# A change to a kernel

A Trainium2 kernel in raw Bass for eight cores. Each change is traced through the code before it is run; then its result is given, and at the end why.

## The inputs

From the reference program:

~~~python
D_MODEL = 1024
BATCH = 16
SEQ = 2048
DEPTH = 2
EPS = 1e-6
POOL_WINDOWS = (2, 4, 8, 16)
POOL_GROUPS = 4
POOL_DH = D_MODEL // 8
POOL_WIDTH = POOL_GROUPS * POOL_DH
CONV_WIDTH = D_MODEL // 2
CONV_K = 3
AB_IN = POOL_WIDTH + 3 * CONV_WIDTH
AB_OUT = POOL_WIDTH + CONV_WIDTH
SGU_CHUNK = 128
SGU_GROUPS = 4
SGU_DH = D_MODEL // 8
SGU_WIDTH = SGU_GROUPS * SGU_DH
SB_HEADS = 8
SB_DH = 64
SB_WIDTH = SB_HEADS * SB_DH
SB_BLOCK = 128
CD_IN = 2 * SGU_WIDTH + 3 * SB_WIDTH
CD_OUT = SGU_WIDTH + SB_WIDTH
D_FF = 4 * D_MODEL
N_AB = (DEPTH + 1) // 2
N_CD = DEPTH // 2
kernel_name = 'hybrid_pool_conv_sgu_stickbreak_trunk'
def setup_inputs(seed: int = 0) -> dict:
    key = jax.random.key(seed)
    ks = jax.random.split(key, 20)
    nrm = jax.random.normal
    f32 = jnp.float32
    res_scale = 1.0 / math.sqrt(2 * DEPTH)
    return {
        'x': nrm(ks[0], (BATCH, SEQ, D_MODEL), f32),
        'mix_norm_g': 1.0 + 0.01 * nrm(ks[1], (DEPTH, D_MODEL), f32),
        'mlp_norm_g': 1.0 + 0.01 * nrm(ks[2], (DEPTH, D_MODEL), f32),
        'ab_w_in': nrm(ks[3], (N_AB, D_MODEL, AB_IN), f32) * D_MODEL ** -0.5,
        'pool_w': nrm(ks[4], (N_AB, POOL_GROUPS, POOL_DH, POOL_DH), f32) * POOL_DH ** -0.5,
        'pool_scale': 1.0 + 0.02 * nrm(ks[5], (N_AB, POOL_GROUPS, POOL_DH), f32),
        'conv_w': nrm(ks[6], (N_AB, CONV_K, CONV_WIDTH), f32) * CONV_K ** -0.5,
        'conv_b': 0.01 * nrm(ks[7], (N_AB, CONV_WIDTH), f32),
        'ab_w_out': nrm(ks[8], (N_AB, AB_OUT, D_MODEL), f32) * AB_OUT ** -0.5 * res_scale,
        'cd_w_in': nrm(ks[9], (N_CD, D_MODEL, CD_IN), f32) * D_MODEL ** -0.5,
        'sgu_norm_g': 1.0 + 0.01 * nrm(ks[10], (N_CD, SGU_WIDTH), f32),
        'sgu_norm_b': 0.01 * nrm(ks[11], (N_CD, SGU_WIDTH), f32),
        'sgu_w': nrm(ks[12], (N_CD, SGU_GROUPS, SGU_CHUNK, SGU_CHUNK), f32) * SGU_CHUNK ** -0.5,
        'sgu_b': 1.0 + 0.01 * nrm(ks[13], (N_CD, SGU_GROUPS, SGU_CHUNK), f32),
        'cd_w_out': nrm(ks[14], (N_CD, CD_OUT, D_MODEL), f32) * CD_OUT ** -0.5 * res_scale,
        'mlp_w1': nrm(ks[15], (DEPTH, D_MODEL, D_FF), f32) * D_MODEL ** -0.5,
        'mlp_w2': nrm(ks[16], (DEPTH, D_FF, D_MODEL), f32) * D_FF ** -0.5 * res_scale,
        'final_norm_g': 1.0 + 0.01 * nrm(ks[17], (D_MODEL,), f32),
    }
~~~

## The kernel

This version passes the check below. Parts that the changes do not touch are left out, as marked.

~~~python
import contextlib
import numpy as np
import concourse.bass as bass
import concourse.mybir as mybir
from concourse.bass_utils import run_bass_kernel_spmd
F32 = mybir.dt.float32
BF16 = mybir.dt.bfloat16
AF = mybir.ActivationFunctionType
ALU = mybir.AluOpType
NCORES = 8
SEQ = 2048
D = 1024
NSEQ = 2
EPS = 1e-6
NEG = -30000.0
ENGS = ("pe", "act", "dve", "pool", "sp")
# ... lines 17 to 51 left out
    def __init__(self):
        self.w = None
        self.rs = []
class Op:
    __slots__ = ("eng", "fn", "deps", "dma", "dur", "lat", "nbytes", "idx", "late", "start", "end",
                 "sig", "chan", "val", "val2", "vc", "waits", "succ", "npend", "ready", "aset", "boost")
SEMLAT = 0.12
# ... lines 59 to 66 stand in the diff
    def alias(self, new, old):
        pend = []
        for t in old:
            if t.w is not None:
                pend.append(t.w)
            pend.extend(t.rs)
        pend = list(dict.fromkeys(pend))
        for t in new:
            t.rs = t.rs + pend
    def op(self, eng, fn, rd=(), wr=(), dur=0.1, dma=None, nbytes=0, lat=0.0, aset=None, boost=0.0):
        o = Op()
        o.boost = boost
        o.eng = eng
        o.fn = fn
        o.dma = dma
        o.dur = dur
        o.lat = lat
        o.nbytes = nbytes
        o.aset = aset
        o.idx = len(self.ops)
        o.sig = dma is not None
        deps = {}
        for t in rd:
            if t.w is not None:
                deps[t.w] = 1
        for t in wr:
            if t.w is not None:
                deps[t.w] = 1
            for r in t.rs:
                deps[r] = 1
        o.deps = list(deps)
        for t in rd:
            t.rs.append(o)
        for t in wr:
            t.w = o
            t.rs = []
        self.ops.append(o)
        return o
    def order(self):
# ... lines 106 to 120 left out
        for o in reversed(ops):
            extra = o.dur if o.eng == "pe" else o.dur * STRETCH + SLACK
            if o.dma is not None:
                extra += DMA_FIX + 2.0 * o.nbytes / 1e6 / DMA_RATE
            extra += o.lat
# ... lines 126 to 141 left out
        while len(out) < n:
            best = None
            for e in ENGS:
# ... lines 145 to 148 left out
                else:
                    continue
                if best is None or s < best[0]:
# ... lines 152 to 160 left out
            if o.aset is not None and o.aset != aset:
                if aset is not None:
                    d += 1.4
                aset = o.aset
            free[e] = s + d
            end = s + d
            if o.dma is not None:
                dma_free = max(dma_free, s + d + 0.5) + o.nbytes / 1e6 / DMA_RATE
                end = dma_free + DMA_FIX
            end += o.lat
            o.end = end
# ... lines 172 to 177 stand in the diff
                    x.ready = r
                x.npend -= 1
                if x.npend == 0:
                    heap_push(ready[x.eng], (x.ready, x.idx))
        self.seq = out
        return out
    def place_waits(self):
# ... lines 185 to 187 left out
        by = {e: [] for e in ENGS}
        for o in self.seq:
            if o.dma is not None:
                g = gen.get(o.dma, 0) + 1
                gen[o.dma] = g
                o.chan = ("dma", o.dma)
# ... lines 194 to 201 left out
            for d in sorted(o.deps, key=lambda d: -d.end):
                if o.eng == "pe" and d.eng == "pe" and d.dma is None:
                    continue
                if c.get(d.chan, -1) >= d.val:
                    continue
# ... lines 207 to 212 left out
            o.waits = list(best.values())
# ... lines 214 to 216 left out
        self.by = by
        self.dma_keys = list(gen)
        for e in ENGS:
            k = 0
            for o in by[e]:
                if o.dma is None and o.sig:
                    k += 1
                    o.val2 = k
    def prepare(self, nc, st, finals):
        esem = {e: st.enter_context(nc.semaphore("s_" + e)) for e in ENGS}
        dsem = {k: st.enter_context(nc.semaphore("d_%d" % i)) for i, k in enumerate(self.dma_keys)}
        def semval(d):
            if d.dma is not None:
                return dsem[d.dma], 16 * d.val
            return esem[d.eng], d.val2
        def run(name, eng):
            for o in self.by[name]:
# ... lines 234 to 237 left out
                if o.dma is not None:
                    ins.then_inc(dsem[o.dma], 16)
                elif o.sig:
                    ins.then_inc(esem[name], 1)
        def wait_for(eng, d):
            s, v = semval(d)
            eng.wait_ge(s, v)
# ... lines 245 to 251 left out
class GOp:
    __slots__ = ("eng", "fn", "waits", "dma", "chan", "val", "sig", "vc", "idx", "val2")
class GSched:
# ... lines 255 to 259 left out
    def alias(self, new_lts, old_lts):
        pend = []
        for t in old_lts:
            if t.w is not None:
                pend.append(t.w)
            pend.extend(t.rs)
        for t in new_lts:
            t.rs = list(t.rs) + pend
    def op(self, eng, fn, reads=(), writes=(), dma_key=None):
        o = GOp()
        o.eng = eng
        o.fn = fn
        o.dma = dma_key is not None
        o.sig = o.dma
        o.idx = len(self.ops[eng])
        deps = []
        for t in reads:
            if t.w is not None:
                deps.append(t.w)
        for t in writes:
            if t.w is not None:
# ... lines 281 to 283 left out
        waits = []
        for d in deps:
            if (not d.dma) and (not o.dma) and d.eng == "pe" and eng == "pe":
                continue
            if cur.get(d.chan, -1) >= d.val:
                continue
# ... lines 290 to 298 left out
        o.waits = list(best.values())
        if o.dma:
            g = self.dma_gen.get(dma_key, 0) + 1
            self.dma_gen[dma_key] = g
            o.chan = ("dma", dma_key)
# ... lines 304 to 357 left out
def _prep_weights(inp):
# ... lines 359 to 401 left out
    cf = np.concatenate([
        gv, rc.reshape(128, 64),
        np.tile(inp["sgu_norm_g"][0].reshape(1, 512), (128, 1)),
        np.tile(inp["sgu_norm_b"][0].reshape(1, 512), (128, 1)),
        np.tile(inp["sgu_b"][0].reshape(1, 512), (128, 1)),
        np.full((128, 512), -0.5, np.float32),
# ... lines 408 to 419 left out
    sg = np.concatenate([wT, tril], axis=1).astype(np.float32)
    return dict(wblk=wblk, wmov=wmov, cf=cf, cb=cb, sg=sg)
def _prep_new(inp):
    def col(v, n):
        return v.reshape(n, 128).T
    cf = np.zeros((128, 144), np.float32)
# ... lines 426 to 437 left out
    bsb = np.ascontiguousarray(np.broadcast_to(inp["sgu_b"][0].reshape(1, 512), (128, 512))).astype(np.float32)
# ... lines 439 to 445 left out
class GeneralBuilder:
# ... lines 447 to 449 left out
        self.S = GSched(nc)
        self.xT, self.wblk, self.wmov, self.cf_d, self.cb_d, self.sg_d, self.oT = dram
# ... lines 452 to 457 left out
        self.blk_use = 0
        self.bank_rr = 0
    def sb(self, name, shape, dt, off=None):
# ... lines 461 to 463 left out
        nbytes = n * (4 if dt == F32 else 2)
        nbytes = (nbytes + 31) // 32 * 32
# ... lines 466 to 475 left out
        self.xn, _ = self.sb("xn", [128, 8, SEQ], BF16)
        self.mix, _ = self.sb("mix", [128, 8, SEQ], BF16)
        self.wring, _ = self.sb("wring", [128, GRING, 1024], BF16)
        self.cf, _ = self.sb("cfs", [128, 2176], F32)
        self.cb, _ = self.sb("cbs", [128, 1152], BF16)
        self.wmt, _ = self.sb("wmt", [128, 512], BF16)
        self.ms, _ = self.sb("ms", [128, 2, 512], F32)
# ... lines 483 to 519 left out
        self.sgst, o = self.sb("sgst", [128, 1024], F32, off=o)
# ... lines 521 to 577 left out
        self.S.alias([t for t in cur if t not in keep], old)
# ... lines 579 to 623 left out
        S = self.S
# ... lines 625 to 631 left out
    def load_x(self, s):
        for t in range(4):
            for c in range(8):
                ts = slice(t * 512, (t + 1) * 512)
                self.S.op("sp", (lambda c, ts: (lambda e: e.dma_start(
                    out=self.hT[:, c, ts], in_=self.xT[s, c * 128:(c + 1) * 128, ts])))(c, ts),
                          writes=[self.L_h[c][t]], dma_key=("h", c, t))
    def rmsnorm(self, gcol, final_seq=None):
        S = self.S
        hT, ms, cf = self.hT, self.ms, self.cf
# ... lines 642 to 647 left out
        for t in range(4):
# ... lines 649 to 655 left out
            S.op("act", (lambda bi, m: (lambda e: e.activation(out=ms[:, m, :], in_=self.bank_ap(bi), func=AF.Ln,
                                                               scale=1.0 / D, bias=cf[:, 60:61])))(bi, m),
                 reads=[self.L_bank[bi], self.L_cf], writes=[self.L_ms[m]])
            S.op("act", (lambda m: (lambda e: e.activation(out=ms[:, m, :], in_=ms[:, m, :], func=AF.Exp,
                                                           scale=-0.5)))(m),
# ... lines 661 to 687 left out
        S = self.S
# ... lines 689 to 709 left out
    def layer0(self):
        S = self.S
        cf = self.cf
# ... lines 713 to 735 left out
        for i in range(4):
# ... lines 737 to 772 left out
            while d < wdw:
                dst = (PX1, PX2)[k % 2]
# ... lines 775 to 797 left out
    def layer1(self):
        S = self.S
        cf = self.cf
# ... lines 801 to 812 left out
        bsb = cf[:, 1152:1664]
# ... lines 814 to 938 left out
    def att_item(self, a, ln, h, Tq, b, zi, avb):
        S = self.S
# ... lines 941 to 981 left out
        def st2():
            rd = L_q + L_k + [self.L_cb, L_Lp] + ([] if first else [L_Cs])
            S.op("pe", lambda pe: zmm(pe, True), reads=rd, writes=L_z)
# ... lines 985 to 1004 left out
    def build(self, st):
        self.blk_total = self.nseq * NBLK
        self.setup()
        for s in range(self.nseq):
            assert self.blk_use == s * NBLK
            self.load_x(s)
# ... lines 1011 to 1013 left out
        return self.S.prepare(st, final_waits=self.out_ops)
class Builder:
    def __init__(self, wseq=None):
        nc = self.nc = bass.Bass("TRN2", target_bir_lowering=False)
        self.S = Sched()
# ... lines 1019 to 1021 left out
        self.cf_d = nc.dram_tensor("cf", [128, 2176], F32, kind="ExternalInput").ap()
        self.cb_d = nc.dram_tensor("cb", [128, 1152], F32, kind="ExternalInput").ap()
        self.sg_d = nc.dram_tensor("sg", [128, 1024], F32, kind="ExternalInput").ap()
        self.ncf_d = nc.dram_tensor("ncf", [128, 144], F32, kind="ExternalInput").ap()
        self.bsb_d = nc.dram_tensor("bsb", [128, 512], F32, kind="ExternalInput").ap()
        self.ncb_d = nc.dram_tensor("ncb", [128, 1408], F32, kind="ExternalInput").ap()
        self.oT = nc.dram_tensor("oT", [NSEQ, D, SEQ], F32, kind="ExternalOutput").ap()
# ... lines 1029 to 1031 left out
        self.recording = wseq is None
        self.wseq = [] if wseq is None else wseq
        self.blk_next = 0
        self.blk_use = 0
        self.blk_free = 0
        self.rr = {}
        self.finals = []
        self.alloc()
    def sb(self, name, shape, dt, at=None):
# ... lines 1041 to 1043 left out
        nbytes = (n * (2 if dt == BF16 else 4) + 31) // 32 * 32
        if at is None:
            at = self.off
            self.off += nbytes
            assert self.off <= self.lim, (name, self.off)
        return self.nc.alloc_sbuf_tensor_at(name, list(shape), dt, offset=at), at, at + nbytes
    def alloc(self):
        nc = self.nc
        new = self.sb
        self.h = [new("h%d" % s, [128, 2, 8, 512], F32)[0] for s in range(2)]
        xn = [new("xn%d" % s, [128, 2, 8, 512], BF16) for s in range(2)]
        self.xn = [x[0] for x in xn]
        hid = [new("hid%d" % i, [128, 2, 8, 512], BF16) for i in range(2)]
        self.hid = [x[0] for x in hid]
        mx = [new("mix%d" % i, [128, 2, 8, 512], BF16) for i in range(2)]
        self.mx = [x[0] for x in mx]
        self.ring = new("ring", [128, RING, 1024], BF16)[0]
        self.Kh = [new("Kh%d" % s, [128, 4, 256], BF16)[0] for s in range(2)]
        self.Vh = [new("Vh%d" % s, [128, 2, 512], BF16)[0] for s in range(2)]
        self.cf = new("cfs", [128, 144], F32)[0]
        self.R = new("R", [128, 4, 128], F32)[0]
        self.cb = new("cbs", [128, 1408], BF16)[0]
# ... lines 1066 to 1072 stand in the diff
        self.prh = [new("prh%d" % s, [128, 4, 2], F32)[0] for s in range(2)]
        self.pah = [new("pah%d" % s, [128, 4, 16], F32)[0] for s in range(2)]
        self.AT = [new("AT%d" % i, [128, 6, 128], BF16)[0] for i in range(NAT)]
        self.st6 = new("st6", [128, 8, 8], F32)[0]
        at = mx[1][1]
        self.K, _, at = new("K", [128, 4, 1024], BF16, at=at)
        self.V, _, at = new("V", [128, 8, 512], BF16, at=at)
        at = hid[0][1]
        self.XB, _, at = new("XB", [128, 1024], F32, at=at)
        self.PR, _, at = new("PR", [128, 1026], F32, at=at)
        self.Y, _, at = new("Y", [128, 1024], F32, at=at)
        self.PA, _, at = new("PA", [128, 1040], F32, at=at)
        self.X1, _, at = new("X1", [128, 1040], F32, at=at)
        self.X2, _, at = new("X2", [128, 1040], F32, at=at)
# ... lines 1087 to 1093 stand in the diff
        self.stg = [[], []]
        for s in range(2):
            at = xn[s][1]
            for j in range(2):
                self.keep[s][j], _, at = new("keep%d%d" % (s, j), [128, 768], F32, at=at)
                self.C[s][j], _, at = new("C%d%d" % (s, j), [128, 768], F32, at=at)
                self.A[s][j], _, at = new("A%d%d" % (s, j), [128, 768], BF16, at=at)
            assert at <= xn[s][2]
            for j in range(8):
                self.stg[s].append(new("stg%d%d" % (s, j), [128, 512], F32, at=xn[s][1] + j * 2048)[0])
        self.t_h = [[[T() for c in range(8)] for t in range(2)] for s in range(2)]
        self.t_xn = [[[T() for c in range(8)] for t in range(2)] for s in range(2)]
        self.t_hid = [[[T() for c in range(8)] for t in range(2)] for i in range(2)]
        self.t_mx = [[[T() for c in range(8)] for t in range(2)] for i in range(2)]
# ... lines 1108 to 1110 left out
        self.t_cf, self.t_R, self.t_cb, self.t_wmt, self.t_fl, self.t_sg, self.t_ones = T(), T(), T(), T(), T(), T(), T()
        self.t_ms = [T(), T()]
# ... lines 1113 to 1127 left out
    def mx_all(self, i):
        return [x for t in self.t_mx[i] for x in t]
# ... lines 1130 to 1133 left out
    def kv_all(self):
        return [x for a in self.t_K for x in a] + self.t_V
    def att_all(self):
        return self.t_keep + self.t_C + self.t_A
    def bank(self, kind):
        l = BANKS[kind]
        i = self.rr.get(kind, 0)
        self.rr[kind] = i + 1
        return l[i % len(l)]
# ... lines 1143 to 1149 stand in the diff
            src = self.wblk[b] if kind == 0 else self.wmov[b][:, j * 1024:(j + 1) * 1024]
            self.S.op("pool", (lambda slot, src: (lambda e: e.dma_start(out=self.ring[:, slot, :], in_=src)))(slot, src),
                      rd=gate, wr=[self.t_ring[slot]], dur=0.55, dma=("ring", slot), nbytes=230000)
            self.blk_next += 1
    def take(self, key):
        if self.recording:
            self.wseq.append(key)
        self.prefetch()
        assert self.wseq[self.blk_use] == key
        slot = self.blk_use % RING
        self.blk_use += 1
        return slot
    def release(self):
        self.blk_free = self.blk_use
        self.prefetch()
    def mms(self, out, pairs, rd, wr, dur, skip=False):
# ... lines 1166 to 1172 left out
        return self.S.op("pe", fn, rd=rd, wr=wr, dur=dur)
    def acc(self, out, l, r, start, stop, rd, wr, dur=0.22):
        return self.S.op("pe", lambda e: e.matmul(out, lhsT=l, rhs=r, start=start, stop=stop), rd=rd, wr=wr, dur=dur)
    def act(self, out, in_, func, rd, wr, n, aset=None, **kw):
        return self.S.op("act", lambda e: e.activation(out=out, in_=in_, func=func, **kw), rd=rd, wr=wr,
                         dur=0.17 + n * 0.00083, aset=aset)
    def tt(self, eng, out, a, b, op, rd, wr, dur):
        return self.S.op(eng, lambda e: e.tensor_tensor(out=out, in0=a, in1=b, op=op), rd=rd, wr=wr, dur=dur)
    def stt(self, out, a, sc, b, op0, op1, rd, wr, dur=0.8, eng="dve"):
        return self.S.op(eng, lambda e: e.scalar_tensor_tensor(out=out, in0=a, scalar=sc, in1=b, op0=op0, op1=op1),
                         rd=rd, wr=wr, dur=dur)
    def ts(self, eng, out, a, s1, s2, op0, op1, rd, wr, dur):
        kw = {} if op1 is None else {"op1": op1}
        return self.S.op(eng, lambda e: e.tensor_scalar(out=out, in0=a, scalar1=s1, scalar2=s2, op0=op0, **kw),
                         rd=rd, wr=wr, dur=dur)
    def cp(self, eng, out, a, rd, wr, dur):
        return self.S.op(eng, lambda e: e.tensor_copy(out=out, in_=a), rd=rd, wr=wr, dur=dur)
    def proj(self, key, src, t_src, evac, tiles=(0, 1), fine=False):
        slot = self.take(key)
        tr = self.t_ring[slot]
        for t in tiles:
            bi = self.bank("g")
            if fine:
# ... lines 1196 to 1199 left out
                continue
            pairs = [(self.ring[:, slot, k * 128:(k + 1) * 128], src[:, t, k, :]) for k in range(8)]
            self.mms(self.bap(bi), pairs, [tr] + list(t_src[t]), [self.t_bank[bi]], MM8)
            evac(t, bi)
        self.release()
    def setup(self):
        S = self.S
# ... lines 1207 to 1237 stand in the diff
        steps = []
        def squares(q):
            def f():
                r = range(q * 4, q * 4 + 4)
                self.act(xn[:, t, q * 4:q * 4 + 4, :], h[:, t, q * 4:q * 4 + 4, :], AF.Square,
                         [th[c] for c in r], [tx[c] for c in r], 2048)
            return f
        st = {}
        def sums():
            self.tt("dve", xn[:, t, 0:4, :], xn[:, t, 0:4, :], xn[:, t, 4:8, :], ALU.add, tx, tx[0:4], 1.22)
            self.tt("dve", xn[:, t, 0:2, :], xn[:, t, 0:2, :], xn[:, t, 2:4, :], ALU.add, tx[0:4], tx[0:2], 0.69)
            self.tt("dve", xn[:, t, 0, :], xn[:, t, 0, :], xn[:, t, 1, :], ALU.add, tx[0:2], tx[0:1], 0.43)
        def rstd():
            bi = self.bank("n")
            if fine:
                for c in range(8):
                    self.acc(self.bap(bi), self.ones[:], xn[:, t, c, :], c == 0, c == 7, [tx[c], self.t_ones], [self.t_bank[bi]])
            else:
                self.mms(self.bap(bi), [(self.ones[:], xn[:, t, 0, :])], [tx[0], self.t_ones], [self.t_bank[bi]], 0.3)
            m = self.rr.get("ms", 0) % 2
            self.rr["ms"] = m + 1
            st["m"] = m
            self.act(self.ms[m][:], self.bap(bi), AF.Ln, [self.t_bank[bi], self.t_cf], [self.t_ms[m]], 512, aset="ln",
                     scale=1.0 / D, bias=self.cf[:, 60:61])
            self.act(self.ms[m][:], self.ms[m][:], AF.Exp, [self.t_ms[m]], [self.t_ms[m]], 512, aset="ln", scale=-0.5)
        def apply(c0, c1):
            def f():
                m = st["m"]
                for c in range(c0, c1):
                    g = self.cf[:, gcol + c:gcol + c + 1]
                    if final is None:
                        self.stt(xn[:, t, c, :], h[:, t, c, :], g, self.ms[m][:], ALU.mult, ALU.mult,
                                 [th[c], self.t_ms[m], self.t_cf], [tx[c]])
# ... lines 1271 to 1276 stand in the diff
                        self.finals.append(S.op("sp", (lambda dst, j: (lambda e: e.dma_start(out=dst, in_=self.stg[s][j][:])))(dst, j),
# ... lines 1278 to 1284 stand in the diff
    def norm(self, s, gcol, final=None):
        return self.norm_tile(s, 0, gcol, final) + self.norm_tile(s, 1, gcol, final)
    def layer0_in(self, s, p, m, tiles=(0, 1), first=True, last=True):
        S = self.S
        mx, tm = self.mx[m], self.t_mx[m]
        xn, tx = self.xn[s], self.t_xn[s]
        cf = self.cf
        XB, PR, Y, PA, X1, X2, pb = self.XB, self.PR, self.Y, self.PA, self.X1, self.X2, self.pb
        t0 = tiles[0]
        W = 512 * len(tiles)
        fw = W / 1024.0
        fresh = p == 0 and t0 == 0
        more = p == 0 or tiles[-1] == 0
        def begin():
# ... lines 1299 to 1305 stand in the diff
                    bi = self.bank("pool")
                    c = (t - t0) * 512
                    self.mms(self.bap(bi), [(self.cb[:, 128 + g * 128:256 + g * 128], pb[:, c:c + 512])],
                             [self.t_cb, self.t_pb], [self.t_bank[bi]], 0.25)
                    self.act(mx[:, t, g, :], self.bap(bi), AF.Copy, [self.t_bank[bi], self.t_cf], [tm[t][g]], 512,
                             scale=cf[:, 40 + g:41 + g])
            return f
        def xb_step(i):
            def f():
                if i == 0:
                    begin()
                def ev(t, bi):
                    c = (t - t0) * 512
                    self.act(XB[:, c:c + 512], self.bap(bi), AF.Copy, [self.t_bank[bi]], [self.t_XB[t - t0]], 512)
                self.proj((0, 4 * i, 0), xn, tx, ev, tiles, fine=fresh and i == 0)
            return f
        def gc_step(i):
            def f():
                if fresh:
                    S.op("pool", lambda e: e.memset(PR[:, 0:2], 0.0), wr=[self.t_PR], dur=0.1)
                else:
                    self.cp("pool", PR[:, 0:2], self.prh[s][:, i, :], [self.t_prh[s][i]], [self.t_PR], 0.3)
                def ev(t, bi):
                    c = (t - t0) * 512
                    self.tt("dve", PR[:, 2 + c:514 + c], self.bap(bi), XB[:, c:c + 512], ALU.mult,
                            [self.t_bank[bi], self.t_XB[t - t0]], [self.t_PR], 0.69)
                self.proj((0, 4 * i + 1, 0), xn, tx, ev, tiles)
                w0, w1, w2 = (cf[:, 44 + k * 4 + i:45 + k * 4 + i] for k in range(3))
                b = cf[:, 56 + i:57 + i]
                self.act(Y[:, 0:W], PR[:, 2:2 + W], AF.Identity, [self.t_PR, self.t_cf], [self.t_Y], W, scale=w2, bias=b)
                self.stt(Y[:, 0:W], PR[:, 1:1 + W], w1, Y[:, 0:W], ALU.mult, ALU.add, [self.t_PR, self.t_Y, self.t_cf],
                         [self.t_Y], 0.15 + 1.15 * fw)
                self.stt(Y[:, 0:W], PR[:, 0:W], w0, Y[:, 0:W], ALU.mult, ALU.add, [self.t_PR, self.t_Y, self.t_cf],
                         [self.t_Y], 0.15 + 1.15 * fw)
                if more:
                    self.cp("pool", self.prh[s][:, i, :], PR[:, W:W + 2], [self.t_PR], [self.t_prh[s][i]], 0.35)
            return f
        def gb_step(i):
            def f():
                def ev(t, bi):
                    c = (t - t0) * 512
                    self.tt("dve", mx[:, t, 4 + i, :], self.bap(bi), Y[:, c:c + 512], ALU.mult,
                            [self.t_bank[bi], self.t_Y], [tm[t][4 + i]], 0.69)
                self.proj((0, 4 * i + 2, 0), xn, tx, ev, tiles)
                if i > 0:
                    pool_mm(4 - i)()
            return f
        def a_step(i):
            def f():
                g = 3 - i
                wdw = 2 ** (g + 1)
                if fresh:
                    S.op("pool", lambda e: e.memset(PA[:, 0:16], 0.0), wr=[self.t_PA[2]], dur=0.1)
                else:
                    self.cp("pool", PA[:, 0:16], self.pah[s][:, g, :], [self.t_pah[s][g]], [self.t_PA[2]], 0.37)
                def ev(t, bi):
                    c = (t - t0) * 512
                    self.act(PA[:, 16 + c:528 + c], self.bap(bi), AF.Copy, [self.t_bank[bi]], [self.t_PA[t - t0]], 512)
                self.proj((0, 4 * i + 3, 0), xn, tx, ev, tiles)
                tPA = self.t_PA[0:len(tiles)] + [self.t_PA[2]]
                src, tsrc = PA, tPA
                d = 1
                k = 0
                while d < wdw:
                    dst, td = ((X1, self.t_X1), (X2, self.t_X2))[k % 2]
                    k += 1
                    lo = 2 * d
                    self.tt("pool", dst[:, lo:16 + W], src[:, lo:16 + W], src[:, lo - d:16 + W - d], ALU.add, list(tsrc),
                            [td], 0.15 + 1.9 * fw)
                    src, tsrc = dst, [td]
                    d *= 2
                tmp, tt_ = ((X2, self.t_X2), (X1, self.t_X1))[(k - 1) % 2]
                self.stt(pb[:, 0:W], src[:, 16:16 + W], 1.0 / wdw, PA[:, 16:16 + W], ALU.mult, ALU.subtract,
                         list(tsrc) + tPA, [self.t_pb], 0.15 + 1.07 * fw)
                if fresh:
                    self.tt("dve", tmp[:, 16:32], src[:, 16:32], cf[:, 80 + g * 16:96 + g * 16], ALU.mult,
                            list(tsrc) + [self.t_cf], [tt_], 0.16)
                    self.tt("dve", pb[:, 0:16], tmp[:, 16:32], PA[:, 16:32], ALU.subtract, [tt_] + tPA,
                            [self.t_pb], 0.16)
                if more:
                    self.cp("pool", self.pah[s][:, g, :], PA[:, W:W + 16], tPA, [self.t_pah[s][g]], 0.35)
# ... lines 1387 to 1390 left out
        def end():
            pool_mm(0)()
            if last:
                S.alias(self.hid_all(0) + self.hid_all(1), self.conv_all())
        return steps, end
    def resid(self, s, c):
        def ev(t, bi):
            self.tt("dve", self.h[s][:, t, c, :], self.bap(bi), self.h[s][:, t, c, :], ALU.add,
                    [self.t_bank[bi], self.t_h[s][t][c]], [self.t_h[s][t][c]], 0.69)
        return ev
    def out_proj(self, s, l, m):
        base = 16 if l == 0 else 100
        return [(lambda c: (lambda: self.proj((0, base + c, 0), self.mx[m], self.t_mx[m], self.resid(s, c))))(c)
                for c in range(8)]
    def down_tiles(self, s, l, q):
# ... lines 1406 to 1408 left out
        def step(t, c):
            def f():
                if t == 0:
                    slots.append(self.take((0, base + q * 16 + 8 + c, 0)))
                slot = slots[c]
                bi = self.bank("g")
                pairs = [(self.ring[:, slot, k * 128:(k + 1) * 128], hd[:, t, k, :]) for k in range(8)]
                self.mms(self.bap(bi), pairs, [self.t_ring[slot]] + list(td[t]), [self.t_bank[bi]], MM8)
                self.resid(s, c)(t, bi)
                if t == 1:
                    self.blk_free += 1
                    self.prefetch()
            return f
        return [step(0, c) for c in range(8)], [step(1, c) for c in range(8)]
    def mlp(self, s, l):
        base = 24 if l == 0 else 108
        xn, tx = self.xn[s], self.t_xn[s]
        def up(q, j):
            def f():
                hd, td = self.hid[q % 2], self.t_hid[q % 2]
                def ev(t, bi):
                    tb = self.t_bank[bi]
                    self.act(self.bap(bi), self.bap(bi), AF.Relu, [tb], [tb], 450)
                    self.act(hd[:, t, j, :], self.bap(bi), AF.Square, [tb], [td[t][j]], 512)
                self.proj((0, base + q * 16 + j, 0), xn, tx, ev)
            return f
        def down(q, c):
            def f():
                self.proj((0, base + q * 16 + 8 + c, 0), self.hid[q % 2], self.t_hid[q % 2], self.resid(s, c))
# ... lines 1438 to 1442 left out
    def layer1_in(self, s, p):
        S = self.S
        mx, tm = self.mx[0], self.t_mx[0]
        xn, tx = self.xn[s], self.t_xn[s]
        cf = self.cf
# ... lines 1448 to 1450 left out
                def f():
                    if n == 0:
                        for j in range(4):
                            slots.append(self.take((1, which, j)))
                    t = n // 4
                    c0 = (n % 4) * 128
                    bi = self.bank("g")
                    pairs = [(xn[:, t, k, c0:c0 + 128], self.ring[:, slots[k // 2], (k % 2) * 512:(k % 2) * 512 + 512])
                             for k in range(8)]
                    self.mms(self.bap(bi), pairs, [self.t_ring[x] for x in slots] + tx[t], [self.t_bank[bi]], MM8)
                    evac(n, bi)
                    if n == 7:
                        self.release()
# ... lines 1464 to 1487 left out
        def gate(t, g):
            def f():
                bi = self.bank("n")
                tb = self.t_bank[bi]
                ba = self.bap(bi)
                def fn(pe):
                    ins = None
                    for n in range(4):
                        ins = pe.matmul(ba[:, n * 128:(n + 1) * 128], lhsT=self.vnb[:, t * 4 + n, g * 128:(g + 1) * 128],
                                        rhs=self.wmt[:, g * 128:(g + 1) * 128], start=True, stop=True, skip_group_check=True)
                    return ins
                S.op("pe", fn, rd=[self.t_vnb[t * 4 + n] for n in range(4)] + [self.t_wmt], wr=[tb], dur=0.3)
                b3 = ba.rearrange("p (n t) -> p n t", n=4)
                self.stt(b3, b3, cf[:, 61 + g:62 + g], self.R[:, g:g + 1, :].broadcast_to([128, 4, 128]), ALU.mult, ALU.add,
                         [tb, self.t_cf, self.t_R], [tb], 0.75)
                self.tt("dve", mx[:, t, g, :], ba, mx[:, t, g, :], ALU.mult, [tb, tm[t][g]], [tm[t][g]], 0.69)
# ... lines 1504 to 1514 left out
        def last():
            for f in gates:
                f()
            S.alias(self.hid_all(1), self.t_vnb)
        return steps, last
    def attention(self, s, p):
        S = self.S
        mx, tm = self.mx[0], self.t_mx[0]
# ... lines 1523 to 1526 left out
        def begin():
            S.alias(self.att_all(), self.xn_all(s))
            for j in range(2):
                S.op("pool", (lambda j: (lambda e: e.memset(self.A[s][j][:], 0.0)))(j), wr=[self.t_A[j]], dur=0.75)
        def unit(a, t, qb):
            def f():
# ... lines 1533 to 1551 left out
                def fz(pe):
                    ins = None
                    for lo, hi, src in segs:
                        for hh in range(2):
                            hp = slice(hh * 64, hh * 64 + 64)
                            ins = pe.matmul(self.bap(zb[hh])[:, lo:hi], lhsT=mx[hp, t, 4 + a, qb * 128:(qb + 1) * 128],
# ... lines 1558 to 1560 left out
                S.op("pe", fz, rd=rk + [tm[t][4 + a]], wr=zt, dur=0.35)
                z2 = self.ps[zb[0] // 2][:].rearrange("p (b n) -> p b n", b=2)
                k2 = keep[:].rearrange("p (b n) -> p b n", b=2)
                self.act(k2[:, :, c0:384], z2[:, :, c0:384], AF.Sigmoid, zt, [tk], 2 * (384 - c0), aset="sig", scale=-0.125)
                if c0 == 0:
                    S.op("dve", lambda e: e.tensor_tensor_scan(out=C[:, ::-1], data0=keep[:, ::-1], data1=floor[:, ::-1],
                                                               initial=1.0, op0=ALU.mult, op1=ALU.max),
                         rd=[tk, self.t_cb], wr=[tC], dur=1.75)
                else:
                    for hh in range(2):
                        lo, hi = hh * 384 + c0, hh * 384 + 384
                        S.op("dve", (lambda lo, hi: (lambda e: e.tensor_tensor_scan(
                            out=C[:, lo:hi][:, ::-1], data0=keep[:, lo:hi][:, ::-1], data1=floor[:, lo:hi][:, ::-1],
                            initial=1.0, op0=ALU.mult, op1=ALU.max)))(lo, hi),
                             rd=[tk, self.t_cb], wr=[tC], dur=0.2 + 0.0021 * (hi - lo))
                C2 = C[:].rearrange("p (b n) -> p b n", b=2)
                A2 = A[:].rearrange("p (b n) -> p b n", b=2)
                if gi > 2:
                    self.nfl = self.rr.get("fl", 0)
                    self.rr["fl"] = self.nfl + 2
                    fo = self.flags[:, self.nfl:self.nfl + 2].rearrange("p (b n) -> p b n", b=2)
                    self.cp("pool", fo, C2[:, :, 0:1], [tC], [self.t_fl], 0.5)
                self.tt("dve", A2[:, :, c0:383], C2[:, :, c0 + 1:384], C2[:, :, c0:383], ALU.subtract, [tC], [tA],
# ... lines 1584 to 1586 left out
                S.op("sp", lambda e: e.dma_start_transpose(out=self.AT[ai][:], in_=A[:]), rd=[tA], wr=[self.t_AT[ai]],
                     dur=1.4, dma=("AT", ai), nbytes=300000, lat=1.2)
# ... lines 1589 to 1603 left out
                S.op("pe", fv, rd=rv + [self.t_AT[ai]], wr=[self.t_bank[pb]], dur=0.4)
                if qb == 3:
                    self.cp("dve", mx[:, t, 4 + a, :], self.bap(pb), [self.t_bank[pb]], [tm[t][4 + a]], 0.69)
# ... lines 1607 to 1612 left out
        def end():
# ... lines 1614 to 1616 left out
            S.alias(self.xn_all(s), self.att_all())
        steps.append(end)
        return steps
    def weave(self, main, side, upto=1.0, after=0.0):
        n = len(main)
        m = len(side)
        done = 0
        for i, f in enumerate(main):
            f()
            x = ((i + 1) / n - after) / (upto - after)
            want = min(m, max(0, int(m * x + 1e-9)))
            while done < want:
                side[done]()
                done += 1
        for g in side[done:]:
            g()
    def program(self):
        self.setup()
        for p in range(2):
            if p == 0:
                for f in self.norm_tile(0, 0, 0, fine=True):
                    f()
                ma, ea = self.layer0_in(0, 0, 0, (0,), True, False)
# ... lines 1640 to 1651 stand in the diff
                           + self.norm_tile(1, 0, 0) + self.norm_tile(1, 1, 0))
                l0()
                ma, ea = self.layer0_in(1, 1, 1, (0,), True, False)
                mb, eb = self.layer0_in(1, 1, 1, (1,), False, True)
                self.weave(ma[:8] + self.out_proj(0, 0, 0) + ma[8:], [])
                ea()
                self.weave(mb, self.norm(0, 8))
                eb()
            self.weave(self.mlp(0, 0), [])
            self.weave(self.out_proj(1, 0, 1), self.norm(0, 16))
            i0, e0 = self.layer1_in(0, p)
            self.weave(i0, self.norm(1, 8), upto=0.7)
            e0()
            self.weave(self.mlp(1, 0), self.attention(0, p), upto=0.75)
            self.weave(self.out_proj(0, 1, 0), self.norm(1, 16))
            i1, e1 = self.layer1_in(1, p)
# ... lines 1668 to 1676 stand in the diff
                side = self.norm(0, 32, final=1)
            self.weave(self.mlp(1, 1)[:56], side)
            d0, d1 = self.down_tiles(1, 1, 3)
            self.weave(d0, [])
            if p == 0:
                self.weave(d1, self.norm_tile(1, 0, 32, final=0) + [lambda: self.load_x(1, 1, (0,))])
            else:
                self.weave(d1, self.norm_tile(1, 0, 32, final=1))
        for f in self.norm_tile(1, 1, 32, final=1, fine=True):
            f()
        self.flag()
    def flag(self):
        S = self.S
        n = self.rr["fl"]
        t2, t3, t4 = T(), T(), T()
        S.op("dve", lambda e: e.tensor_reduce(out=self.fl2[:, 0:1], in_=self.flags[:, 0:n], axis=mybir.AxisListType.X, op=ALU.max),
             rd=[self.t_fl], wr=[t2], dur=0.4)
# ... lines 1694 to 1696 left out
        self.flag_op = self.cp("dve", self.fl4[:, 0:1], self.bap(bi)[:, 0:1], [self.t_bank[bi]], [t4], 0.1)
        self.flag_op.sig = True
    def build(self):
        nc = self.nc
        S = self.S
        S.order()
        S.place_waits()
        with contextlib.ExitStack() as st:
            run, wait_for = S.prepare(nc, st, self.finals)
            gbar = st.enter_context(nc.semaphore("gbar"))
            dram = (self.xT, self.wblk, self.wmov, self.cf_d, self.cb_d, self.sg_d, self.oT)
            general = GeneralBuilder(nc, dram, self.ps).build(st)
            block = st.enter_context(nc.Block())
# ... lines 1710 to 1720 stand in the diff
                        eng.wait_ge(gbar, 1)
                        general(name, eng)
                return f
            block.tensor(body("pe"))
            block.scalar(body("act"))
            block.vector(body("dve"))
            block.gpsimd(body("pool"))
            block.sync(body("sp"))
# ... lines 1729 to 1736 left out
def kernel(**inputs):
# ... lines 1738 to 1750 left out
    res = run_bass_kernel_spmd(nc, in_maps, core_ids=list(range(NCORES)))
    out = np.empty((NCORES * NSEQ, SEQ, D), np.float32)
    for c in range(NCORES):
        out[c * NSEQ:(c + 1) * NSEQ] = res.results[c]["oT"].transpose(0, 2, 1)
    return out
~~~

## The check

Each version is built for the chip and then run in the instruction-level simulator with its race detector on. The run must end, and the outputs must be finite and agree with the reference within bounds. A version can fail by a data race, a semaphore race, a deadlock, NaN or inf, wrong values, a read of memory that it has not written, or a refusal by the build. The simulator fills memory that was never written with NaN and refuses most reads of bytes that still belong to an earlier tile. The race detector takes semaphore waits and drains, with what follows from them, as order. Queue order serves between TensorE's matmuls and transposes, except in the row-tile case below; on another engine it does not order a compute instruction's write after an earlier compute instruction's read, whatever the distance. It also counts as data races, when nothing orders them, two engines on one PSUM bank and 32-partition quadrant, reads included; two matmuls from different row tiles of one tiling mode into one bank and quadrant; and two Pool instructions in which different Q7 cores both read or both write the same 16 partitions, the cores being counted from each operand's start partition. A wait on an engine's compute instruction covers its earlier compute instructions. Most reads of SBUF or PSUM bytes last written under another tensor's name are refused, padding included.

## Change 1, to the kernel above

~~~diff
--- before.py
+++ after.py
@@ -59,8 +59,10 @@
 SLACK = 0.3
 STRETCH = 1.3
 MARGIN = 0.6
+DMARGIN = 5.0
+AMARGIN = 1.5
 DMA_FIX = 2.8
-DMA_RATE = 0.25
+DMA_RATE = 0.23
 class Sched:
     def __init__(self):
         self.ops = []
@@ -172,6 +174,8 @@
             out.append(o)
             for x in o.succ:
                 r = end + SEMLAT
+                if o.dma is not None and x.dma is None and o.eng == "sp":
+                    r += DMARGIN if o.lat == 0.0 else AMARGIN
                 if x.eng == "pe":
                     r = end if e == "pe" else r + MARGIN
                 if r > x.ready:
@@ -1066,7 +1070,7 @@
         self.wmt = new("wmt", [128, 512], BF16)[0]
         self.ones = new("ones", [128, 128], BF16)[0]
         self.ms = [new("ms%d" % i, [128, 512], F32)[0] for i in range(2)]
-        self.flags = new("flags", [128, 256], F32)[0]
+        self.flags = new("flags", [128, 208], F32)[0]
         self.fl2 = new("fl2", [128, 8], F32)[0]
         self.fl3 = new("fl3", [128, 2], BF16)[0]
         self.fl4 = new("fl4", [128, 2], mybir.dt.int32)[0]
@@ -1087,7 +1091,7 @@
         self.pb, _, at = new("pb", [128, 1024], BF16, at=at)
         assert at <= hid[1][2]
         self.vnb = new("vnb", [128, 8, 512], BF16, at=hid[1][1])[0]
-        self.sgst = new("sgst", [128, 1024], F32, at=mx[1][1])[0]
+        self.sgst = new("sgst", [128, 1024], F32)[0]
         self.keep = [[None, None], [None, None]]
         self.C = [[None, None], [None, None]]
         self.A = [[None, None], [None, None]]
@@ -1143,7 +1147,7 @@
     def bap(self, i):
         return self.ps[i // 2][:, (i % 2) * 512:(i % 2) * 512 + 512]
     def prefetch(self):
-        gate = [self.t_h[0][0][6]] if self.blk_use == 0 else []
+        gate = [self.t_h[0][0][4]] if self.blk_use == 0 else []
         while not self.recording and self.blk_next < len(self.wseq) and self.blk_next < self.blk_free + RING:
             slot = self.blk_next % RING
             kind, b, j = self.wseq[self.blk_next]
@@ -1207,31 +1211,31 @@
         S.op("dve", lambda e: e.memset(self.ones[:], 1.0), wr=[self.t_ones], dur=0.1)
         S.op("sp", lambda e: e.dma_start(out=self.cf[:], in_=self.ncf_d), wr=[self.t_cf], dur=0.4, dma="cf", nbytes=73728,
              boost=1000.0)
-        self.load_x(0, 0)
+        self.load_x(0, 0, (0,))
         self.prefetch()
+        self.load_x(0, 0, (1,), [self.t_h[0][0][7]])
         S.op("pool", lambda e: e.dma_start(out=self.cb[:], in_=self.ncb_d), rd=[self.t_h[0][1][7]], wr=[self.t_cb], dur=0.55,
              dma="cb", nbytes=300000)
-        S.op("sp", lambda e: e.dma_start(out=self.sgst[:], in_=self.sg_d), wr=[self.t_sg], dur=0.4, dma="sg", nbytes=524288)
-        S.op("sp", lambda e: e.dma_start(out=self.R[:].rearrange("p g t -> p (g t)"), in_=self.bsb_d), wr=[self.t_R],
-             dur=0.4, dma="bsb", nbytes=262144)
         for i in range(NAT):
             S.op("pool", (lambda i: (lambda e: e.memset(self.AT[i][:], 0.0)))(i), wr=[self.t_AT[i]], dur=0.75)
     def setup2(self):
         S = self.S
+        S.op("sp", lambda e: e.dma_start(out=self.sgst[:], in_=self.sg_d), wr=[self.t_sg], dur=0.4, dma="sg", nbytes=524288)
+        S.op("sp", lambda e: e.dma_start(out=self.R[:].rearrange("p g t -> p (g t)"), in_=self.bsb_d), wr=[self.t_R],
+             dur=0.4, dma="bsb", nbytes=262144)
         self.tt("dve", self.wmt[:], self.sgst[:, 0:512], self.sgst[:, 512:1024], ALU.mult, [self.t_sg], [self.t_wmt], 0.7)
-        S.alias(self.mx_all(1), [self.t_sg])
         bi = self.bank("n")
         self.mms(self.bap(bi), [(self.ones[:], self.wmt[:])], [self.t_ones, self.t_wmt], [self.t_bank[bi]], 0.3)
         ba = self.bap(bi)
         for g in range(4):
             self.stt(self.R[:, g, :], ba[:, g * 128:(g + 1) * 128], self.cf[:, 65 + g:66 + g], self.R[:, g, :],
                      ALU.mult, ALU.add, [self.t_bank[bi], self.t_cf, self.t_R], [self.t_R], 0.35)
-    def load_x(self, s, p, tiles=(0, 1)):
+    def load_x(self, s, p, tiles=(0, 1), after=()):
         for t in tiles:
             for c in range(8):
                 src = self.xT[s, c * 128:(c + 1) * 128, p * 1024 + t * 512:p * 1024 + (t + 1) * 512]
                 self.S.op("sp", (lambda t, c, src: (lambda e: e.dma_start(out=self.h[s][:, t, c, :], in_=src)))(t, c, src),
-                          wr=[self.t_h[s][t][c]], dur=0.45, dma=("h", s, t, c), nbytes=262144)
+                          rd=list(after), wr=[self.t_h[s][t][c]], dur=0.45, dma=("h", s, t, c), nbytes=262144)
     def norm_tile(self, s, t, gcol, final=None, fine=False):
         S = self.S
         h, xn, th, tx = self.h[s], self.xn[s], self.t_h[s][t], self.t_xn[s][t]
@@ -1271,6 +1275,13 @@
                     else:
                         j = t * 4 + c % 4
                         tw = tx[2 * (c % 4):2 * (c % 4) + 2]
+                        if fine:
+                            self.tt("pool" if c % 3 == 2 else "dve", h[:, t, c, :], h[:, t, c, :], self.ms[m][:], ALU.mult,
+                                    [th[c], self.t_ms[m]], [th[c]], 1.05 if c % 3 == 2 else 0.72)
+                            dst = self.oT[s, c * 128:(c + 1) * 128, final * 1024 + t * 512:final * 1024 + (t + 1) * 512]
+                            self.finals.append(S.op("act" if c % 2 else "sp", (lambda dst, c: (lambda e: e.dma_start(
+                                out=dst, in_=h[:, t, c, :])))(dst, c), rd=[th[c]], dur=0.4, dma=("out", s, j), nbytes=262144))
+                            continue
                         self.stt(self.stg[s][j][:], h[:, t, c, :], g, self.ms[m][:], ALU.mult, ALU.mult,
                                  [th[c], self.t_ms[m], self.t_cf], tw, dur=0.86)
                         dst = self.oT[s, c * 128:(c + 1) * 128, final * 1024 + t * 512:final * 1024 + (t + 1) * 512]
@@ -1278,7 +1289,12 @@
                                                 rd=tw, dur=0.4, dma=("out", s, j), nbytes=262144))
             return f
         def square(c):
-            return lambda: self.act(xn[:, t, c, :], h[:, t, c, :], AF.Square, [th[c]], [tx[c]], 512)
+            def f():
+                self.act(xn[:, t, c, :], h[:, t, c, :], AF.Square, [th[c]], [tx[c]], 512)
+                if final is not None:
+                    self.act(h[:, t, c, :], h[:, t, c, :], AF.Copy, [th[c], self.t_cf], [th[c]], 512,
+                             scale=self.cf[:, gcol + c:gcol + c + 1])
+            return f
         if fine:
             return [square(c) for c in range(8)] + [rstd, apply(0, 4), apply(4, 8)]
         return [squares(0), squares(1), sums, rstd, apply(0, 4), apply(4, 8)]
@@ -1299,7 +1315,7 @@
             if first:
                 S.alias(self.conv_all(), self.hid_all(0) + self.hid_all(1))
                 if m == 1:
-                    S.alias(self.mx_all(1), self.kv_all() + [self.t_sg])
+                    S.alias(self.mx_all(1), self.kv_all())
         def pool_mm(g):
             def f():
                 for t in tiles:
@@ -1640,12 +1656,13 @@
                 mb, eb = self.layer0_in(0, 0, 0, (1,), False, True)
                 self.weave(ma, self.norm_tile(0, 1, 0), upto=0.5)
                 ea()
-                self.weave(mb, [self.setup2, lambda: self.load_x(1, 0)] + self.norm(1, 0))
+                self.weave(mb, [lambda: self.load_x(1, 0, (0, 1), [self.t_mx[0][0][4]])] + self.norm(1, 0))
                 eb()
                 m1, l1 = self.layer0_in(1, 0, 1)
                 self.weave(m1[:8] + self.out_proj(0, 0, 0), [])
                 self.weave(m1[8:], self.norm(0, 8))
                 l1()
+                self.setup2()
             else:
                 m0, l0 = self.layer0_in(0, 1, 0)
                 self.weave(m0, self.norm_tile(1, 1, 32, final=0) + [lambda: self.load_x(1, 1, (1,))]
@@ -1668,9 +1685,9 @@
             self.weave(i1, self.norm(0, 24), upto=0.7)
             e1()
             m = self.mlp(0, 1)
-            self.weave(m[:32], self.attention(1, p), upto=0.85)
+            self.weave(m[:40], self.attention(1, p), upto=0.75)
             self.weave(self.out_proj(1, 1, 0), [])
-            self.weave(m[32:], self.norm(1, 24), upto=0.5)
+            self.weave(m[40:], self.norm(1, 24), upto=0.5)
             if p == 0:
                 side = self.norm(0, 32, final=0) + [lambda: self.load_x(0, 1)] + self.norm(0, 0)
             else:
@@ -1710,11 +1727,11 @@
             def body(name):
                 def f(eng):
                     run(name, eng)
+                    wait_for(eng, self.flag_op)
+                    far = eng.value_load(self.fl4[0:1, 0:1])
                     if name == "sp":
                         for d in self.finals:
                             wait_for(eng, d)
-                    wait_for(eng, self.flag_op)
-                    far = eng.value_load(self.fl4[0:1, 0:1])
                     with eng.If(far != 0):
                         if name == "sp":
                             eng.sem_inc(gbar, 1)
~~~

### Trace

1. The diff, in order.
   - Scheduler: `DMARGIN`, `AMARGIN`, `DMA_RATE`, and a later `r` for sp DMA successors (instruction order only).
   - `flags` goes from 256 to 208 columns.
   - `sgst` leaves `mx[1]` for its own 4096 bytes.
   - The prefetch gate moves from h chunk 6 to chunk 4.
   - Setup: x tile 1 loads after chunk 7. The `sg` and `bsb` DMAs move to `setup2`, which moves after `l1()`, and two `t_sg` aliases go.
   - `load_x` gains `after`.
   - `norm_tile`: in the fine final form, h is scaled in place and sent from h on sp and act, key `("out", s, j)`.
   - MLP weave cut at 40 instead of 32.
   - The flag wait stands before the waits on `finals`.

2. Scheduler constants. `r += DMARGIN if o.lat == 0.0 else AMARGIN` changes only `x.ready`. An op is still pushed only at `x.npend == 0`, so each producer precedes its consumer in `seq`, and waits come from `o.deps`. The hunk reorders but drops no dependency.

3. `flags`. Are 208 columns enough? `self.rr["fl"] = self.nfl + 2` runs where `gi > 2`. A sequence has 2048/128 = 16 query blocks, so 3..15 gives 13. Four values of `a` and two sequences give 13*4*2 = 104 units and 208 columns. The first writes 0:2, a middle one 102:104, the last 206:208. The line that defines `gi` is left out, but the count matches the new size exactly. `tensor_reduce` reads 0:208, all written.

4. Space for `sgst`. Growth is 4096 - 192 = 3904 bytes.
   - Large buffers: h 65536, xn, hid and mx 32768 each, together 163840.
   - Others: Kh and Vh 8192, cf 576, R 2048, cb 2816, wmt 1024, ones 256, ms 4096, flags 832, fl2 to fl4 96, prh 64, pah 512, st6 256, sgst 4096.
   - That makes 188704, plus RING*2048 and NAT*1536.
   
   `RING`, `NAT` and `lim` are left out, so the total cannot be formed.

5. Removed aliases. `t_sg` guarded `mx[1]` because `sgst` lay on it. Its bytes are now its own, so neither alias has anything left to guard. In `setup2` the `sg` DMA writes `t_sg` before the `wmt` product reads it, and the `bsb` DMA writes `t_R` before the four `stt` ops. The first reader of `wmt` and `R` is `gate` in `layer1_in`, called after `l1()` and `self.setup2()`. Names and bytes agree.

6. Loading gates. `load_x(0, 0, (0,))` runs before `prefetch`, so chunk 4 has a writer. Tile 1 follows with `rd` on chunk 7, already written. `cb` reads `t_h[0][1][7]`, written by that second call. Can the gate on `t_mx[0][0][4]` be circular? That tile is written by `gb_step(0)` of `ma`, which needs x of sequence 0 only, and `load_x(1, 0, ...)` comes later. No cycle forms.

7. MLP weave. `m[:40]` and `m[40:]` cover the list once. Attention of sequence 1 uses `xn[1]` and `mx[0]`, while this MLP reads `xn[0]` and the hid buffers. `norm(1, 24)` still follows attention's final alias.

8. Fine norm arithmetic. Is the square taken from scaled h? `square(c)` issues Square of h into xn, then Copy with the gain into h. The Copy writes `th[c]`, of which Square is a reader, so its deps hold Square and a wait is placed on act. The sum uses unscaled h, and the output is h*g*rstd. With `final=None` the Copy is skipped. ScalarE takes a per-partition scale, as the Trainium skill states for activation (ScalarE: Activation LUTs).

9. New apply ops. `c % 3 == 2` puts chunks 2 and 5 on Pool, the rest on dve. All operands are SBUF fp32 from partition 0, so each Q7 core keeps its own partitions. Each op reads and writes `th[c]` after the Copy and after `t_ms[m]`. The DMA reads `th[c]` after the product. No data access is left unordered.

10. DMA semaphores of the last tile. `j = t * 4 + c % 4` with t = 1 gives c = 0 and c = 4 both j = 4, key `("out", 1, 4)`. The parities match, so both go on sp; c = 1 and 5 share j = 5 on act. Each key has one semaphore: `dsem[k]`, raised 16 per DMA. In half 0 the same key is used twice, values 16 and 32. The final tile adds c = 0 at 48 and c = 4 at 64.

11. Is c = 4 held until the DMA of c = 0 has landed? In the old form `stt` wrote `tw`, the same two tokens for c = 0 and 4, and the DMA had `rd=tw`. The second `stt` therefore waited for the first DMA, which kept one transfer per semaphore. The new branch reaches `continue` before that. Its DMA has `rd=[th[c]]`, and `th[0]` and `th[4]` are different tokens. The product for c = 4 depends on its Copy and on `ms`, neither of which touches the DMA of c = 0. Nothing printed links them; lines 194 to 201 are left out, but deps are made in `op` from tokens alone.

12. Who waits? On sp, `for d in self.finals: wait_for(eng, d)` waits in program order, so for c = 0 it asks key j = 4 for at least 48 before c = 4 asks for 64. Both DMAs are already issued by then. From 32, eight increments of c = 0 and eight of c = 4 give 48, so different increments can meet the wait. The Trainium skill warns of just this for two DMAs in flight that share one semaphore, and says completion is not FIFO per issuing engine (DMA: Bandwidth & Descriptors). The same holds for j = 5, 6 and 7. The later wait for 64 covers the data but does not settle the meaning of the wait for 48.

13. Half-0 uses of the key stay clean: the staged path still chains c and c + 4 through `tw`. The Square ops of the last tile write `tx` after those DMAs, so 16 and 32 are reached before the last pair starts.

14. Tail order. `wait_for(eng, self.flag_op)` and the load now stand before the `finals` waits on sp. `gbar` is still raised inside the If, after those waits. The flag does not depend on the outputs, so no cycle appears.

15. Weighing. Values, data order and loading gates close. The space total is unresolved but shows no overflow. The finding is the pair of unordered output DMAs on one semaphore with a wait at the intermediate value, present on every schedule the printed code allows. The forecast is a semaphore race at the final output waits. The remaining doubt is whether the detector treats increments from one issuing queue as ordered.

Verdict before the run: it fails with a semaphore race (chance of passing: 32 in 100).

### Result

The version failed with a semaphore race.

~~~text
SemaphoreRace: SP (I-57230) waits for semaphore $169 d_64 >= 48, which can be met by Activation (I-37436) (incremented it to 48) and also by Activation (I-37438) (incremented it to 64): on hardware the wait may pass after either.
~~~

## Trying a fix

Steps 10 to 12 found it: 48 and 64 on d_64 are the Activation DMAs of c and c + 4, with c = 1 or 3. With the wait for 48 kept, the repair needs one transfer at a time per semaphore; ("h", s, t, c) supplies that for all eight chunks without new semaphores.

~~~diff
--- before.py
+++ after.py
@@ -1281,5 +1281,5 @@
                             dst = self.oT[s, c * 128:(c + 1) * 128, final * 1024 + t * 512:final * 1024 + (t + 1) * 512]
                             self.finals.append(S.op("act" if c % 2 else "sp", (lambda dst, c: (lambda e: e.dma_start(
-                                out=dst, in_=h[:, t, c, :])))(dst, c), rd=[th[c]], dur=0.4, dma=("out", s, j), nbytes=262144))
+                                out=dst, in_=h[:, t, c, :])))(dst, c), rd=[th[c]], dur=0.4, dma=("h", s, t, c), nbytes=262144))
                             continue
                         self.stt(self.stg[s][j][:], h[:, t, c, :], g, self.ms[m][:], ALU.mult, ALU.mult,
~~~

Each h key carries two loads, at 16 and 32. The output follows the second load through th[c], so its 48 comes after every increment an earlier wait counted, and nothing exceeds 48. The out keys end at 32, chained by tw. Odd chunks mix sp loads with an act store, as the failing version already mixed issuers on one key. The semaphore count and SBUF total stay put. A fault hidden behind the first is the main risk. Chance of passing: 87 in 100.

The patched version passed the check.

The run confirms that one key per chunk ends the race; the patched version was not run on a chip. The patch cures the fault and gives up none of the change's overlap. The forecast's "The out keys end at 32" holds only for `("out", 1, 4)` to `("out", 1, 7)`. The other out keys serve two pairs and reach 64, also chained by `tw`. No other printed place drops the chain.

## Why change 1 failed

The deciding rule comes from the message, and DMA: Bandwidth & Descriptors agrees: two DMAs in flight on one semaphore can fill a count together. Before the change, the `tw` tokens held the second transfer until the first had landed. By the code a chip would lose nothing: SP also waits for 64 on that semaphore before it ends or raises `gbar`, and nothing printed acts on 48 alone (not run).

The trace in hindsight. The forecast was right, by the real cause. Steps 11 and 12 decided it. Step 12 worked the SP pair, while the message names an Activation pair, which it covers with j = 5 and 7. Its "Both DMAs are already issued by then" does not carry over to that pair: the end of SP's own list says nothing of what Activation has issued. The race needs only that both can be in flight, so this changes nothing.

Step 5 is false in "The first reader of `wmt` and `R` is `gate`": in `setup2` the `mms` call reads `wmt` and the `stt` calls read `R`, both after their writers, so it changes nothing.

The byte sum 188704 and the 208 flag columns recount correctly. Step 3 rested on the left-out definition of `gi`, step 4 on left-out limits; the patched version keeps both layouts and passed. The result settles step 15's doubt: queue order does not order the increments.

To carry over. When a change takes DMAs off a staging buffer whose tokens chained them, check every semaphore key they still share: a wait at an intermediate multiple of 16 needs the next DMA on that key held until the first has landed.
